# Forget-gate mixer: decay rows broadcast straight from SBUF, gate bias loaded early, log-sigmoid chain reordered on the Vector and Scalar engines

A Trainium2 kernel in raw Bass, reviewed for correctness before it was run.

## The reference

~~~python
import math
import jax, jax.numpy as jnp
from jax import lax
import numpy as np
D_MODEL = 1024
BATCH = 1
SEQ = 512
DEPTH = 2
DEC_BATCH = 1
DEC_SEQ = 32
PAST_LEN = 256
CHUNK = 64
HEAD_DIM = 64
H_A = 8
H_B = 4
H_C = 16
D_A = H_A * HEAD_DIM
D_B = H_B * 2 * HEAD_DIM
D_C = H_C * HEAD_DIM
IN_AB = 3 * D_A + 3 * D_B
IN_C = 3 * D_C + H_C
A_LEFT_CHUNKS = 8
A_PAST = A_LEFT_CHUNKS * CHUNK
A_BAND = A_PAST + CHUNK
REL_CLIP = 128
D_FF = 2816
N_SUB = 3
MACARON_W = 0.5
Q_BLOCK = 128
EPS = 1e-6
NEG_INF = -1e30
FORGET_BIAS_INIT = 3.0
ATTN_SCALE = HEAD_DIM ** -0.5
kernel_name = 'hybrid_chunk_stream_encoder_step'
def _rmsnorm(x, g):
    x32 = x.astype(jnp.float32)
    y = x32 * lax.rsqrt(jnp.mean(x32 * x32, axis=-1, keepdims=True) + EPS)
    return (y * g.astype(jnp.float32)).astype(x.dtype)
def _swiglu(h, wg, wu, wd):
    return (jax.nn.silu(h @ wg) * (h @ wu)) @ wd
def _alibi_slopes(n):
    return jnp.asarray([2.0 ** (-8.0 * (i + 1) / n) for i in range(n)], jnp.float32)
def _lambda_init(li):
    return 0.8 - 0.6 * math.exp(-0.3 * li)
def _ada(c, w, b):
    mod = jax.nn.silu(c) @ w + b
    return mod.reshape(c.shape[0], N_SUB, 3, c.shape[-1])
def _sub_in(x, mod, i, g_pre):
    return _rmsnorm(x, g_pre) * (1.0 + mod[:, i, 1][:, None]) + mod[:, i, 0][:, None]
def _sub_out(x, mod, i, g_post, out, res_w):
    return x + res_w * (1.0 + mod[:, i, 2][:, None]) * _rmsnorm(out, g_post)
def _blocks(a):
    b, s = a.shape[:2]
    return jnp.moveaxis(a.reshape((b, s // Q_BLOCK, Q_BLOCK) + a.shape[2:]), 1, 0)
def _unblocks(a):
    a = jnp.moveaxis(a, 0, 1)
    return a.reshape((a.shape[0], a.shape[1] * a.shape[2]) + a.shape[3:])
def _band(a):
    b, s = a.shape[:2]
    nc = s // CHUNK
    ap = jnp.pad(a, ((0, 0), (A_PAST, 0), (0, 0), (0, 0)))
    ac = ap.reshape((b, nc + A_LEFT_CHUNKS, CHUNK) + a.shape[2:])
    return jnp.concatenate([ac[:, j:j + nc] for j in range(A_LEFT_CHUNKS + 1)], axis=2)
def _chunk_relpos_core(q, k, v, q_pos, k_pos, valid, table):
    rel = jnp.clip(q_pos[:, None] - k_pos[None, :], -REL_CLIP, REL_CLIP) + REL_CLIP
    bias = table.astype(jnp.float32)[:, rel]
    s = jnp.einsum('bcqhd,bckhd->bchqk', q, k).astype(jnp.float32) * ATTN_SCALE + bias[None, None]
    s = jnp.where(valid[None, :, None, None, :], s, NEG_INF)
    p = jax.nn.softmax(s, axis=-1).astype(v.dtype)
    return jnp.einsum('bchqk,bckhd->bcqhd', p, v)
def _diff_core(q, k, v, q_pos, k_pos, lam, slopes):
    s = jnp.einsum('bqhid,bkhid->bhiqk', q, k).astype(jnp.float32) * ATTN_SCALE
    dist = jnp.abs(q_pos[:, None] - k_pos[None, :]).astype(jnp.float32)
    s = s - slopes[None, :, None, None, None] * dist[None, None, None]
    vis = (k_pos[None, :] // CHUNK) <= (q_pos[:, None] // CHUNK)
    s = jnp.where(vis, s, NEG_INF)
    p = jax.nn.softmax(s, axis=-1)
    attn = (p[:, :, 0] - lam * p[:, :, 1]).astype(v.dtype)
    return jnp.einsum('bhqk,bkhd->bqhd', attn, v)
def _forget_core(q, k, v, dq, dk, q_pos, k_pos):
    s = jnp.einsum('bqhd,bkhd->bhqk', q, k).astype(jnp.float32) * ATTN_SCALE
    s = s + jnp.swapaxes(dq, 1, 2)[..., :, None] - jnp.swapaxes(dk, 1, 2)[..., None, :]
    s = jnp.where(k_pos[None, :] <= q_pos[:, None], s, NEG_INF)
    p = jax.nn.softmax(s, axis=-1).astype(v.dtype)
    return jnp.einsum('bhqk,bkhd->bqhd', p, v)
def _mixer_ab(h, w_in, w_out, relpos, lam_vec, subln, lam_init, cache):
    bsz, t = h.shape[:2]
    proj = h @ w_in
    qa, ka, va, qb, kb, vb = jnp.split(
        proj, [D_A, 2 * D_A, 3 * D_A, 3 * D_A + D_B, 3 * D_A + 2 * D_B], axis=-1)
    qa = qa.reshape(bsz, t, H_A, HEAD_DIM)
    ka = ka.reshape(bsz, t, H_A, HEAD_DIM)
    va = va.reshape(bsz, t, H_A, HEAD_DIM)
    qb = qb.reshape(bsz, t, H_B, 2, HEAD_DIM)
    kb = kb.reshape(bsz, t, H_B, 2 * HEAD_DIM)
    vb = vb.reshape(bsz, t, H_B, 2 * HEAD_DIM)
    lv = lam_vec.astype(jnp.float32)
    lam = jnp.exp(jnp.sum(lv[0] * lv[1])) - jnp.exp(jnp.sum(lv[2] * lv[3])) + lam_init
    slopes = _alibi_slopes(H_B)
    if cache is None:
        nc = t // CHUNK
        valid = (jnp.arange(nc)[:, None] * CHUNK - A_PAST + jnp.arange(A_BAND)[None, :]) >= 0
        out_a = _chunk_relpos_core(qa.reshape(bsz, nc, CHUNK, H_A, HEAD_DIM), _band(ka), _band(va),
                                   A_PAST + jnp.arange(CHUNK), jnp.arange(A_BAND), valid, relpos)
        pos = jnp.arange(t)
        kb4 = kb.reshape(bsz, t, H_B, 2, HEAD_DIM)
        out_b = _unblocks(lax.map(lambda xs: _diff_core(xs[0], kb4, vb, xs[1], pos, lam, slopes),
                                  (_blocks(qb), pos.reshape(-1, Q_BLOCK))))
        w = min(A_PAST, t)
        new = (ka[:, t - w:], va[:, t - w:], kb, vb)
    else:
        cak, cav, cbk, cbv = cache
        past = cbk.shape[1]
        w = cak.shape[1]
        q_pos = past + jnp.arange(t)
        k_pos_a = jnp.concatenate([past - w + jnp.arange(w), q_pos])
        ka_all = jnp.concatenate([cak, ka], axis=1)[:, None]
        va_all = jnp.concatenate([cav, va], axis=1)[:, None]
        out_a = _chunk_relpos_core(qa[:, None], ka_all, va_all, q_pos, k_pos_a,
                                   jnp.ones((1, w + t), dtype=bool), relpos)
        kb_all = jnp.concatenate([cbk, kb], axis=1).reshape(bsz, past + t, H_B, 2, HEAD_DIM)
        vb_all = jnp.concatenate([cbv, vb], axis=1)
        out_b = _diff_core(qb, kb_all, vb_all, q_pos, jnp.arange(past + t), lam, slopes)
        new = (ka, va, kb, vb)
    out_a = out_a.reshape(bsz, t, D_A)
    out_b = (_rmsnorm(out_b, subln) * (1.0 - lam_init)).reshape(bsz, t, D_B)
    return jnp.concatenate([out_a, out_b], axis=-1) @ w_out, new
def _mixer_c(h, w_in, b_f, w_out, cache):
    bsz, t = h.shape[:2]
    proj = h @ w_in
    q, k, v, fl = jnp.split(proj, [D_C, 2 * D_C, 3 * D_C], axis=-1)
    q = q.reshape(bsz, t, H_C, HEAD_DIM)
    k = k.reshape(bsz, t, H_C, HEAD_DIM)
    v = v.reshape(bsz, t, H_C, HEAD_DIM)
    logf = jax.nn.log_sigmoid(fl.astype(jnp.float32) + b_f.astype(jnp.float32))
    if cache is None:
        dcum = jnp.cumsum(logf, axis=1)
        pos = jnp.arange(t)
        out = _unblocks(lax.map(lambda xs: _forget_core(xs[0], k, v, xs[1], dcum, xs[2], pos),
                                (_blocks(q), _blocks(dcum), pos.reshape(-1, Q_BLOCK))))
    else:
        ck, cv, clf = cache
        past = ck.shape[1]
        dpast = jnp.cumsum(clf.astype(jnp.float32), axis=1)
        dpast = dpast - dpast[:, -1:]
        dq = jnp.cumsum(logf, axis=1)
        out = _forget_core(q, jnp.concatenate([ck, k], axis=1), jnp.concatenate([cv, v], axis=1),
                           dq, jnp.concatenate([dpast, dq], axis=1),
                           past + jnp.arange(t), jnp.arange(past + t))
    return out.reshape(bsz, t, D_C) @ w_out, (k, v, logf)
def setup_inputs(seed: int = 0) -> dict:
    key = jax.random.key(seed)
    ks = jax.random.split(key, 32)
    n_even = (DEPTH + 1) // 2
    n_odd = DEPTH // 2
    a_win = min(A_PAST, PAST_LEN)
    def nrm(k, shape, s):
        return jax.random.normal(k, shape, jnp.float32) * s
    return {
        'x_prompt': nrm(ks[0], (BATCH, SEQ, D_MODEL), 1.0),
        'x_sample': nrm(ks[1], (DEC_BATCH, DEC_SEQ, D_MODEL), 1.0),
        'c_prompt': nrm(ks[2], (BATCH, D_MODEL), 1.0),
        'c_sample': nrm(ks[3], (DEC_BATCH, D_MODEL), 1.0),
        'cache_a_k': nrm(ks[4], (n_even, DEC_BATCH, a_win, H_A, HEAD_DIM), 1.0),
        'cache_a_v': nrm(ks[5], (n_even, DEC_BATCH, a_win, H_A, HEAD_DIM), 1.0),
        'cache_b_k': nrm(ks[6], (n_even, DEC_BATCH, PAST_LEN, H_B, 2 * HEAD_DIM), 1.0),
        'cache_b_v': nrm(ks[7], (n_even, DEC_BATCH, PAST_LEN, H_B, 2 * HEAD_DIM), 1.0),
        'cache_c_k': nrm(ks[8], (n_odd, DEC_BATCH, PAST_LEN, H_C, HEAD_DIM), 1.0),
        'cache_c_v': nrm(ks[9], (n_odd, DEC_BATCH, PAST_LEN, H_C, HEAD_DIM), 1.0),
        'cache_c_logf': jax.nn.log_sigmoid(FORGET_BIAS_INIT + nrm(ks[10], (n_odd, DEC_BATCH, PAST_LEN, H_C), 1.0)),
        'w_ada': nrm(ks[11], (DEPTH, D_MODEL, 3 * N_SUB * D_MODEL), 0.1 * D_MODEL ** -0.5),
        'b_ada': nrm(ks[12], (DEPTH, 3 * N_SUB * D_MODEL), 0.02),
        'norm_pre': 1.0 + nrm(ks[13], (DEPTH, N_SUB, D_MODEL), 0.05),
        'norm_post': 1.0 + nrm(ks[14], (DEPTH, N_SUB, D_MODEL), 0.05),
        'ffn_w_gate': nrm(ks[15], (DEPTH, 2, D_MODEL, D_FF), D_MODEL ** -0.5),
        'ffn_w_up': nrm(ks[16], (DEPTH, 2, D_MODEL, D_FF), D_MODEL ** -0.5),
        'ffn_w_down': nrm(ks[17], (DEPTH, 2, D_FF, D_MODEL), D_FF ** -0.5),
        'w_in_ab': nrm(ks[18], (n_even, D_MODEL, IN_AB), D_MODEL ** -0.5),
        'w_out_ab': nrm(ks[19], (n_even, D_A + D_B, D_MODEL), (D_A + D_B) ** -0.5),
        'relpos_a': nrm(ks[20], (n_even, H_A, 2 * REL_CLIP + 1), 0.2),
        'lambda_b': nrm(ks[21], (n_even, 4, HEAD_DIM), 0.1),
        'subln_b': 1.0 + nrm(ks[22], (n_even, 2 * HEAD_DIM), 0.05),
        'w_in_c': nrm(ks[23], (n_odd, D_MODEL, IN_C), D_MODEL ** -0.5),
        'b_f': FORGET_BIAS_INIT + nrm(ks[24], (n_odd, H_C), 0.5),
        'w_out_c': nrm(ks[25], (n_odd, D_C, D_MODEL), D_C ** -0.5),
    }
def reference(x_prompt, x_sample, c_prompt, c_sample,
              cache_a_k, cache_a_v, cache_b_k, cache_b_v, cache_c_k, cache_c_v, cache_c_logf,
              w_ada, b_ada, norm_pre, norm_post, ffn_w_gate, ffn_w_up, ffn_w_down,
              w_in_ab, w_out_ab, relpos_a, lambda_b, subln_b, w_in_c, b_f, w_out_c):
    def run(x, c, sample):
        a_k, a_v, b_k, b_v, c_k, c_v, c_lf = [], [], [], [], [], [], []
        for li in range(DEPTH):
            mod = _ada(c, w_ada[li], b_ada[li])
            h = _sub_in(x, mod, 0, norm_pre[li, 0])
            x = _sub_out(x, mod, 0, norm_post[li, 0],
                         _swiglu(h, ffn_w_gate[li, 0], ffn_w_up[li, 0], ffn_w_down[li, 0]), MACARON_W)
            h = _sub_in(x, mod, 1, norm_pre[li, 1])
            j = li // 2
            if li % 2 == 0:
                cache = (cache_a_k[j], cache_a_v[j], cache_b_k[j], cache_b_v[j]) if sample else None
                out, new = _mixer_ab(h, w_in_ab[j], w_out_ab[j], relpos_a[j], lambda_b[j], subln_b[j],
                                     _lambda_init(li), cache)
                a_k.append(new[0]); a_v.append(new[1]); b_k.append(new[2]); b_v.append(new[3])
            else:
                cache = (cache_c_k[j], cache_c_v[j], cache_c_logf[j]) if sample else None
                out, new = _mixer_c(h, w_in_c[j], b_f[j], w_out_c[j], cache)
                c_k.append(new[0]); c_v.append(new[1]); c_lf.append(new[2])
            x = _sub_out(x, mod, 1, norm_post[li, 1], out, 1.0)
            h = _sub_in(x, mod, 2, norm_pre[li, 2])
            x = _sub_out(x, mod, 2, norm_post[li, 2],
                         _swiglu(h, ffn_w_gate[li, 1], ffn_w_up[li, 1], ffn_w_down[li, 1]), MACARON_W)
        return (x, jnp.stack(a_k), jnp.stack(a_v), jnp.stack(b_k), jnp.stack(b_v),
                jnp.stack(c_k), jnp.stack(c_v), jnp.stack(c_lf))
    y_prompt, p_a_k, p_a_v, p_b_k, p_b_v, p_c_k, p_c_v, p_c_logf = run(x_prompt, c_prompt, False)
    y_sample, s_a_k, s_a_v, s_b_k, s_b_v, s_c_k, s_c_v, s_c_logf = run(x_sample, c_sample, True)
    return (y_prompt, y_sample,
            p_a_k, p_a_v, p_b_k, p_b_v, p_c_k, p_c_v, p_c_logf,
            s_a_k, s_a_v, s_b_k, s_b_v, s_c_k, s_c_v, s_c_logf)
_drawn_inputs = setup_inputs
def setup_inputs(seed=0):
    import zlib
    import numpy as np
    out = dict(_drawn_inputs(seed))
    spreads = {}
    factors = {'relpos_a': 2.927}
    for name, (base, spread) in spreads.items():
        noise = np.random.default_rng([zlib.crc32(name.encode()), seed]).standard_normal(out[name].shape)
        drawn = base * np.exp(spread * noise) if base else spread * noise
        out[name] = __import__('jax').numpy.asarray(drawn.astype(out[name].dtype))
    for name, factor in factors.items():
        out[name] = (out[name] * factor).astype(out[name].dtype)
    return out
~~~

## The kernel before

This version passed the check below.

Parts that the change does not touch are left out, as marked.

~~~python
from contextlib import ExitStack
import numpy as np
import concourse.bass as bass
from concourse import mybir
F32 = mybir.dt.float32
F32R = mybir.dt.float32r
I32 = mybir.dt.int32
ALU = mybir.AluOpType
ACT = mybir.ActivationFunctionType
AX = mybir.AxisListType
P = 128
DM = 1024
KT = DM // P
SEQ, DEC, PAST = 512, 32, 256
TOK = SEQ + DEC
HALF = TOK // 2
NG = 4
GT = HALF // NG
QT = SEQ // P
D_FF = 2816
FT = D_FF // P
HD = 64
REL = 128
NSUB = 6
EPS = 1e-6
NEG = -1e30
LAM_INIT = 0.2
PSLOTS = 4
NRAW, NREG = 4, 3
KIND = ["ffn", "ab", "ffn", "ffn", "c", "ffn"]
JOB = 512
JOB_U = 4
JB = JOB // P
START = (0, 2, 1, 3)
NJOB = 2 * 9 * DM // JOB
HEAD = 3
OUT_PART = {"ab": {1: ((0, 0),), 2: ((0, 1),), 4: ((0, 2),), 5: ((0, 3),), 7: ((0, 4),), 8: ((0, 5),), 10: ((0, 6),),
                   11: ((1, 0),), 12: ((1, 1),), 13: ((1, 2),), 14: ((1, 3), (1, 4)), 15: ((1, 5), (1, 6))},
            "c": {s: ((s // 7, s % 7),) for s in range(14)}}
OUT_LAST = {"ab": 3, "c": 6}
DCH = ((0, 8), (8, 7), (15, 7))
ONCE = {"ffn": 6, "ab": 2, "c": 2}
POOL_X = [(6, 7)] * 6
APART = {"ffn": (7,), "ab": (6, 7), "c": (6, 7)}
NORM_V = [(0, 1)] * 5 + [(0, 1, 2, 3)]
FL_DECAY = 15
STEPS = 14
LIN_STEPS = 12
SCORE_STEPS = {0: 2, 2: 2, 4: 4, 8: 2}
TURN_STEPS = {"a": (4, 8, 11), "c": (4, 8, 11), "b": (5, 9, 11), None: (4, 8, 11)}
GU_JOBS = {0: {f: 4 + i for i, f in enumerate((4, 6, 8, 10, 12, 14, 16, 18))},
# ... lines 52 to 54 left out
DN_JOBS = {0: {4 * i: 12 + i for i in range(4)}, 2: {5 * i: 22 + i for i in range(3)},
           3: {5 * i: 31 + i for i in range(3)}, 5: {}}
JOB_ORDER = list(START) + list(range(4, NJOB))
JOB_POS = {n: i for i, n in enumerate(JOB_ORDER)}
ITEMS = 2 * HEAD + FT - HEAD
# ... lines 60 to 178 left out
def program(nc, ins, outs):
    (x_prompt, x_sample, c_prompt, c_sample, ca_k, ca_v, cb_k, cb_v, cc_k, cc_v, cc_logf,
     w_ada, b_ada, norm_pre, norm_post, ffn_wg, ffn_wu, ffn_wd, w_in_ab, w_out_ab, relpos,
     lambda_b, subln_b, w_in_c, b_f, w_out_c) = ins
    (y_p, y_s, pa_k, pa_v, pb_k, pb_v, pc_k, pc_v, pc_lf, sa_k, sa_v, sb_k, sb_v, sc_k, sc_v, sc_lf) = outs
    ws = plan()
    U = ws.units
    def colblocks(w):
        return w.rearrange("(k p) (f n) -> f p k n", p=P, n=P)
    ada_d = [w_ada[l].rearrange("(u k p) (c n) -> c u p k n", p=P, n=JOB, k=2) for l in range(2)]
    gate_d = {j: colblocks(ffn_wg[j // 3, (j % 3) // 2]) for j in (0, 2, 3, 5)}
    up_d = {j: colblocks(ffn_wu[j // 3, (j % 3) // 2]) for j in (0, 2, 3, 5)}
    down_d = {j: colblocks(ffn_wd[j // 3, (j % 3) // 2]) for j in (0, 2, 3, 5)}
    inab_d = colblocks(w_in_ab[0])
    outab_d = colblocks(w_out_ab[0])
    inc_d = colblocks(w_in_c[0][:, 0:3 * DM])
    wfl_d = w_in_c[0][:, 3 * DM:3 * DM + 16].rearrange("(k p) n -> p k n", p=P)
    outc_d = colblocks(w_out_c[0])
    rel_rows = nc.dram_tensor("rel_rows", (8, 384), F32, kind="Internal").ap()
    rel_scratch = nc.dram_tensor("rel_scratch", (8, P, 384), F32, kind="Internal").ap()
    dec_scratch = nc.dram_tensor("decay_scratch", (16, SEQ + PAST + DEC), F32, kind="Internal").ap()
    def job_d(n, u):
        layer, job = divmod(n, NJOB // 2)
        return ada_d[layer][job, u]
    def tokcols(prompt, sample):
        p = prompt.rearrange("(t q) (f n) -> f q t n", q=P, n=P)
        s = sample.rearrange("q (f n) -> f q n", n=P)
        return p, s
    def flat(a):
        return a[0, 0].rearrange("t h d -> t (h d)")
    kv_out = {"a": (tokcols(flat(pa_k), flat(sa_k)), tokcols(flat(pa_v), flat(sa_v))),
              "b": (tokcols(flat(pb_k), flat(sb_k)), tokcols(flat(pb_v), flat(sb_v))),
              "c": (tokcols(flat(pc_k), flat(sc_k)), tokcols(flat(pc_v), flat(sc_v)))}
    cache_in = {n: [flat(a).rearrange("(t q) (f n) -> f q t n", q=P, n=P) for a in kv]
                for n, kv in (("a", (ca_k, ca_v)), ("b", (cb_k, cb_v)), ("c", (cc_k, cc_v)))}
    with ExitStack() as ctx:
        def sem(name):
            return ctx.enter_context(nc.semaphore(name))
# ... lines 217 to 251 left out
        causal = sb("causal", [P, P])
        eps = sb("eps", [P, 1])
        zero = sb("zero", [P, 1])
        warm = sb("warm", [P, 2 * NSUB])
        silu_c = sb("silu_c", [P, KT, 2])
        norms = sb("norms", [P, 2, NSUB, KT])
        ada_b = sb("ada_b", [P, 2, 9 * KT])
        co_scale = sb("co_scale", [P, 2, KT, 2])
        co_shift = sb("co_shift", [P, 2, KT, 2])
        co_gate = sb("co_gate", [P, 2, KT, 2])
        co_tmp = sb("co_tmp", [P, JB, 2])
        neg_max = sb("neg_max", [P, 10])
        row_sum = sb("row_sum", [P, 10])
        row_inv = sb("row_inv", [P, 10])
        neg_slope = sb("neg_slope", [P, 4])
        lam = sb("lam", [P, 8])
        sub_g = sb("sub_g", [P, P])
        b_sq = sb("b_sq", [P, 4, QT + 1])
        b_warm = sb("b_warm", [P, 1])
        f_hl = sb("f_hl", [P, 2, KT, 16], F32R)
        union = cursor[0]
        act_hi = sb("act_hi", [P, FT, TOK], F32R)
        act_lo = sb("act_lo", [P, FT, TOK], F32R)
        end = cursor[0]
        assert end <= nc.sbuf_usable_end, (end, nc.sbuf_usable_end)
        slot_hi = {("r", i): w_hi[:, i] for i in range(NREG)}
        slot_lo = {("r", i): w_lo[:, i] for i in range(NREG)}
        def slots(kind, n, at, cols=P):
            for i in range(n):
                hl = sb_at(f"{kind}_slot{i}", [P, 2, KT, cols], F32R, at + i * size([1, 2, KT, cols]))
                slot_hi[kind, i], slot_lo[kind, i] = hl[:, 0], hl[:, 1]
# ... lines 283 to 325 left out
        cv_nat = sb("cv_nat", [P, 2, 2, P])
        ckT = sb("ckT", [P, 2, PAST])
        probs = sb("probs", [P, PSLOTS, SEQ])
        probsT = sb("probsT", [P, 2, QT, P])
        o_nat = sb("o_nat", [P, 2, P])
        inv_t = sb("inv_t", [P, 2, P])
        mixer_top = cursor[0]
        rel_bias = sb("rel_bias", [P, 8, 2 * P])
        dist = sb("dist", [P, SEQ])
        b_nat = sb("b_nat", [P, 4, QT + 1, P])
        assert cursor[0] <= nc.sbuf_usable_end, (cursor[0], end)
        dist_i = sb_at("dist_i", [P, SEQ], I32, mixer_top + 8 * 1024 + 2048)
        cursor[0] = mixer_top
        dk_b = sb("dk_b", [P, 2, 2, SEQ + PAST + DEC])
        dqT = sb("dqT", [P, QT + 1, 16])
        lf_nat = sb("lf_nat", [P, QT + 1, 16])
        clf_nat = sb("clf_nat", [P, 2, 16])
        bf_col = sb("bf_col", [16, 1])
        logf = sb("logf", [16, TOK])
        decay = sb("decay", [16, SEQ + PAST + DEC])
        assert cursor[0] <= nc.sbuf_usable_end, (cursor[0], end)
        z_t = sb_at("z_t", [16, TOK], F32, mixer_top)
        e_t = sb_at("e_t", [16, TOK], F32, mixer_top + 2176)
        u_t = sb_at("u_t", [16, TOK], F32, mixer_top + 2 * 2176)
        l_t = sb_at("l_t", [16, TOK], F32, mixer_top + 3 * 2176)
        ones16 = sb_at("ones16", [16, TOK], F32, mixer_top + 4 * 2176)
        lin = ctx.enter_context(nc.psum_tensor("lin", [P, 4, 512], F32))
        ps_s = ctx.enter_context(nc.psum_tensor("ps_s", [P, 2, 512], F32))
        ps_t = ctx.enter_context(nc.psum_tensor("ps_t", [P, 512], F32))
        ps_o = ctx.enter_context(nc.psum_tensor("ps_o", [P, 512], F32))
# ... lines 356 to 361 left out
        def groups(a):
            return ((0, slice(0, HALF)),) if a == 0 else ((0, slice(HALF, SEQ)), (1, slice(SEQ, TOK)))
        def two(ap):
            return ap.rearrange("p (a n) -> p a n", a=2)
        def stat(b):
# ... lines 367 to 450 left out
        b_std = sem("b_std")
        b_inv = sem("b_inv")
        b_scaled = sem("b_scaled")
        rel_done = sem("rel_done")
        rel_dram = sem("rel_dram")
        rel_spread = sem("rel_spread")
        rel_loaded = sem("rel_loaded")
        lam_landed = sem("lam_landed")
        lam_done = sem("lam_done")
        fl_done = sem("fl_done")
        fl_act = sem("fl_act")
        fl_in = sem("fl_in")
        fl_ps = sem("fl_ps")
        fl_dram = sem("fl_dram")
        dk_in = [sem(f"dk_in{k}") for k in range(2)]
        masked = sem("masked")
        settled = sem("settled")
        nat_a = sem("nat_a")
        nat_ps = sem("nat_ps")
        nat_v = sem("nat_v")
        stored = sem("stored")
        block = ctx.enter_context(nc.Block())
        def mixer_counts(kind):
            c = [dict(s=0, tr=0, pv=0, ot=0, inv=0, comb=0) for _ in range(10)]
            for st in range(9):
                n = dict(c[st])
# ... lines 477 to 494 left out
        class Stage:
# ... lines 496 to 507 left out
            def ev(self):
                return off[self.kind]["ev"] + (3 + 3 * self.st if self.st else 3)
            def tile_of(self, p_off):
                p = self.st + p_off
                return p // 2 if self.kind == "ab" else p
# ... lines 513 to 593 left out
        def _(sp):
# ... lines 595 to 634 left out
            for j, kind in enumerate(KIND):
                if kind == "ffn":
                    for f in range(FT):
# ... lines 638 to 642 left out
                        if j == 0 and f == 3:
                            sp.wait_ge(rel_dram, 32)
                            sp.dma_start(rel_scratch[:, :, :], rel_rows.rearrange("h (o n) -> h o n", o=1)
                                         .broadcast_to([8, P, 384])).then_inc(rel_spread, 16)
                    for m, c in down_units():
                        k0, tiles = DCH[c]
                        load(("d", j, m, c), down_d[j][m, :, k0:k0 + tiles, :])
                        load_ada()
                else:
                    if kind == "c":
                        load(("f", j), wfl_d, 16)
                    for st in range(8):
# ... lines 655 to 659 left out
                        if kind == "ab" and st == 0:
                            sp.wait_ge(rel_spread, 16)
                            sp.wait_ge(unit_done, ws.after(("d", 0, 7, 2)))
                            for hd in range(8):
                                src = bass.AP(rel_scratch.tensor, 384 * P * hd + P - 1, [[384 - 1, P], [1, 2 * P]])
                                sp.dma_start(rel_bias[:, hd, :], src).then_inc(rel_loaded, 16)
                    for m in range(KT):
                        load(("o", j, m), (outab_d if kind == "ab" else outc_d)[m])
# ... lines 668 to 680 left out
        def _(pool):
# ... lines 682 to 684 left out
            nc.gpsimd.memset(causal[:], 0.0).then_inc(pool_const, 1)
            nc.gpsimd.memset(eps[:], EPS).then_inc(pool_const, 1)
            nc.gpsimd.memset(zero[:], 0.0).then_inc(pool_const, 1)
            nc.gpsimd.memset(sel[:], 0.0).then_inc(pool_const, 1)
# ... lines 689 to 691 left out
            nc.gpsimd.affine_select(out=ident[:], in_=ident[:], compare_op=ALU.not_equal, fill=1.0, base=0,
                                    pattern=[[-1, P]], channel_multiplier=1).then_inc(pool_const, 1)
            nc.gpsimd.affine_select(out=causal[:], in_=causal[:], compare_op=ALU.is_ge, fill=NEG, base=0,
                                    pattern=[[-1, P]], channel_multiplier=1).then_inc(pool_const, 1)
            for g in range(2):
                pool.wait_ge(pool_const, 12 + g)
                nc.gpsimd.memset(sel[HD * g:HD * g + HD, g:g + 1], 1.0).then_inc(pool_const, 1)
            pool.wait_ge(pool_const, 14)
            pool.dma_start(lam_in[:].rearrange("p a d -> p (a d)"),
                           lambda_b[0].rearrange("(o a) d -> o (a d)", o=1).broadcast_to([P, 4 * HD])).then_inc(lam_landed, 16)
            pool.dma_start(sub_g[:], subln_b[0:1, :].broadcast_to([P, P])).then_inc(lam_landed, 16)
            pool.dma_start(rel_in[:], relpos[0]).then_inc(rel_dram, 16)
            def cross(j, m, a):
                n = last_before(j, m, a)
                xs, ys, total = x[:, m, half(a)], y[:, m, half(a)], sums[:, a, 2, :]
                pool.wait_ge(y_done, n + 1)
                if m == 0:
                    nc.gpsimd.tensor_tensor(total, xs, ys, ALU.mult).then_inc(xy_added, 1)
                    return
                pool.wait_ge(xy_added, n - 1)
                q, b = slot_before(j, a, m)
                if q in APART[KIND[j]]:
                    pool.wait_ge(mean_done, 2 + 2 * j + b + 1)
                product = nc.gpsimd.tensor_tensor(xy[:, half(n % 2)], xs, ys, ALU.mult)
                if m in APART[KIND[j]]:
                    product.then_inc(xy_added, 1)
# ... lines 718 to 721 left out
                pool.wait_ge(xy_added, n)
                nc.gpsimd.tensor_tensor(total, total, xy[:, half(n % 2)], ALU.add).then_inc(xy_added, 1)
            xy_n = [0]
            def norm_y(j, a, tiles):
# ... lines 726 to 770 left out
                norm_y(j, 1, range(2, KT))
                add_x(j, 1, (6, 7))
            def kv(st):
                if st.st < 8:
                    n = who(st.kind, st.st)
                    pool.wait_ge(pv_done, st.at("pv"))
                    settle(pool)
                    pool.dma_start(ck_nat[:, st.new], cache_in[n][0][st.tile_of(0)]).then_inc(cache_k[st.new], 16)
                    pool.dma_start(cv_nat[:, st.new], cache_in[n][1][st.tile_of(0)]).then_inc(cache_v[st.new], 16)
                    if n == "c":
                        if st.st == 0:
                            pool.wait_ge(fl_done, FL_DECAY)
                            pool.dma_start(dec_scratch[:, :], decay[:]).then_inc(fl_dram, 16)
                            pool.wait_ge(fl_dram, 16)
                        for hh in range(2):
                            pool.dma_start(dk_b[:, st.new, hh, :],
                                           dec_rows[2 * st.tile_of(0) + hh].broadcast_to([P, SEQ + PAST + DEC])
                                           ).then_inc(dk_in[st.new], 16)
                    pool.wait_ge(tr_out, st.at("tr") + (counts[st.kind][st.st + 1]["tr"] - counts[st.kind][st.st]["tr"]))
                    settle(pool)
                    for src, (dp, ds) in zip((k_nat, v_nat), kv_out[n]):
                        pool.dma_start(dp[st.tile_of(0)], src[:, st.new, 0:QT, :]).then_inc(kv_stored[st.new], 16)
                        pool.dma_start(ds[st.tile_of(0)], src[0:DEC, st.new, QT, :]).then_inc(kv_stored[st.new], 16)
            dec_rows = dec_scratch.rearrange("h (o n) -> h o n", o=1)
            pool.wait_ge(rel_done, 2)
            pool.dma_start(rel_rows[:, :], rel_rev[:]).then_inc(rel_dram, 16)
            for j, kind in enumerate(KIND):
                if kind == "ffn":
                    if j + 1 < NSUB:
                        ffn_end(j)
                    else:
                        last_end(j)
                    continue
                pool.wait_ge(unit_done, ws.after(("d", j - 1, 7, 2)))
                if kind == "ab":
                    nc.gpsimd.iota(dist_i[:], pattern=[[-1, SEQ]], base=SEQ - P, channel_multiplier=1)\
                        .then_inc(pool_const, 1)
                else:
                    pool.dma_start(clf_nat[:], cc_logf[0, 0].rearrange("(t q) h -> q t h", q=P)).then_inc(fl_in, 16)
                    pool.dma_start(bf_col[:], b_f.rearrange("a h -> h a")).then_inc(fl_in, 16)
                stages(kv, kind)
                if kind == "c":
                    pool.wait_ge(fl_act, 4)
                    pool.dma_start(pc_lf[0, 0].rearrange("(t q) h -> q t h", q=P), lf_nat[:, 0:QT, :]).then_inc(lf_stored, 16)
                    pool.dma_start(sc_lf[0, 0], lf_nat[0:DEC, QT, :]).then_inc(lf_stored, 16)
                mixer_end(j)
        @block.tensor
        def _(pe):
            steps = [0]
            def out_part(j, m, k):
                u = U["o", j, m]
                if k == 0:
# ... lines 823 to 938 left out
            def head_bank(j, kind, a, i, name):
# ... lines 940 to 955 left out
                elif k is None:
                    pe.wait_ge(fl_done, 1)
                else:
                    pe.wait_ge(kv_evac, Stage(kind, 0).ev() - 3 + k + 1)
# ... lines 960 to 1053 left out
            def stage(st):
# ... lines 1055 to 1171 left out
                def pair_values(n):
# ... lines 1173 to 1179 left out
                    for b in range(blocks):
                        for hh in (0, 1):
                            hs = slice(HD * hh, HD * hh + HD)
                            if t < QT:
                                lhs, rhs = v_nat[:, par, b, hs], probsT[:, hh, b, :]
                            elif b < 2:
                                lhs, rhs = cv_nat[:, par, b, hs], probsT[:, hh, b, 0:DEC]
                            else:
                                lhs, rhs = v_nat[0:DEC, par, QT, hs], probsT[0:DEC, hh, b, 0:DEC]
                            m = nc.tensor.matmul(ps_o[hs, c], lhs, rhs, start=b == 0, stop=b == blocks - 1)
                    m.then_inc(pv_done, 1)
                def turn_normed(hd, out, out_dec):
                    pe.wait_ge(b_scaled, hd + 1)
                    if hd == 0:
                        pe.wait_ge(kv_evac, evs)
                    else:
                        pe.wait_ge(o_lo_done, 20 + 2 * hd)
                    for t in range(QT):
                        m = nc.tensor.transpose(out[:, t * P:(t + 1) * P], b_nat[:, hd, t, :], ident[:])
                    m.then_inc(ot_ps, 1)
                    nc.tensor.transpose(out_dec, b_nat[0:DEC, hd, QT, :], ident[0:DEC, 0:DEC]).then_inc(ot_ps, 1)
                if st.st == 0:
                    head(st.j, st.kind)
                    if st.kind == "c":
                        pe.wait_ge(var_done, 2 * st.j + 2)
                        pe.wait_ge(fl_in, 32)
                        for t in range(2):
                            m = nc.tensor.transpose(ps_s[0:16, 0, t * P:(t + 1) * P], clf_nat[:, t, :], ident[:])
                        m.then_inc(fl_ps, 1)
                    for i in range(3):
                        turn(i)
                    return
                for s in range(STEPS + 2):
                    if st.new is not None and s < LIN_STEPS:
                        lin_chunk(s, 0)
                        lin_chunk(s, 1)
                    if st.st == 8:
                        for m, k in OUT_PART[st.kind].get(s, ()):
# ... lines 1218 to 1242 left out
            for j, kind in enumerate(KIND):
# ... lines 1244 to 1249 left out
                else:
                    def turn_forget():
                        pe.wait_ge(fl_done, FL_DECAY)
                        for t in range(QT + 1):
                            m = nc.tensor.transpose(ps_s[0:rows(t), 0, 16 * t:16 * t + 16],
# ... lines 1255 to 1282 left out
        def _(act):
# ... lines 1284 to 1327 left out
            def std_out(j, a):
                act.wait_ge(mean_done, 2 + 2 * j + a + 1)
                if a == 0 and KIND[j] == "ffn":
                    act.wait_ge(job_summed, len(jobs_by(j)))
                nc.scalar.activation(root[:, a, 0, :], stat(0), ACT.Sqrt, bias=eps[:, 0:1]).then_inc(std_done, 1)
            def jobs_by(j):
                return list(START) + [n for q in range(j + 1) if q in GU_JOBS for n in
                                      list(GU_JOBS[q].values()) + list(DN_JOBS[q].values())]
            def std_x(j, a):
                act.wait_ge(var_done, 2 + 2 * j + a + 1)
                nc.scalar.activation(root[:, a, 1, :], mean_c[:, a, :], ACT.Sqrt, bias=eps[:, 0:1]).then_inc(std_done, 1)
            def rstd_out(j, a):
                act.wait_ge(spread_done, rstd_at(j, a, 1))
# ... lines 1341 to 1349 left out
            def gate(j, i):
# ... lines 1351 to 1355 left out
                elif j > 0:
                    act.wait_ge(mean_done, 2 + 2 * j)
                nc.scalar.activation(hidden_work(i), gate_out(i, False), ACT.Silu).then_inc(gate_read, 1)
            def act_part(j, i):
                base = ITEMS * ffn_index(j)
# ... lines 1361 to 1523 left out
            for a in (0, 1):
                act.wait_ge(var_done, a + 1)
                nc.scalar.activation(root[:, a, 1, :], mean_c[:, a, :], ACT.Sqrt, bias=eps[:, 0:1]).then_inc(std_done, 1)
            hidden(0, 0, range(0, 4))
            split(("g", 0, 0))
# ... lines 1529 to 1533 left out
                    evac(k, 0)
                hidden(j, 1, range(KT))
                if st.kind == "c":
                    forget_act()
                for k in range(3):
                    evac(k, 1)
                split(("q", j, 1, 0))
                for i in range(3):
                    empty_turn(i)
            def forget_act():
                act.wait_ge(fl_done, 3)
                nc.scalar.activation(e_t[:], e_t[:], ACT.Exp).then_inc(fl_act, 1)
                act.wait_ge(fl_done, 4)
                nc.scalar.activation(l_t[:], u_t[:], ACT.Ln).then_inc(fl_act, 1)
            def stage(st):
                order, att = st.order, st.att
                plan_t = tr_plan(st)
                def evac(k, a=None):
                    halves = (0, 1) if a is None else (a,)
                    act.wait_ge(unit_done, ws.count[("q", st.j, st.st, k), halves[-1]])
                    dst = (kT[:, st.new, :], vT[:], qT[:, st.new, :])[k]
                    src = pair((0, 1, 0)[k]) if a is None else bank((0, 2, 3)[k])
                    nc.scalar.activation(two(dst) if a is None else dst[:, half(a)], src, ACT.Copy,
                                         scale=HD ** -0.5 if k == 2 else 1.0).then_inc(kv_evac, 1)
                def empty_turn(i):
# ... lines 1559 to 1595 left out
                def out_hi(q):
                    t = order[2 * q][0]
                    r = rows(t)
                    act.wait_ge(o_read, st.at("pv") + q + 1)
                    nc.scalar.activation(o_hi[:, st.tile_of(-1), t * P:t * P + r], o_nat[:, q % 2, 0:r], ACT.Copy)\
                        .then_inc(o_hi_done, 1)
                def b_square(q):
                    t = order[2 * q][0]
                    r = rows(t)
                    act.wait_ge(o_read, st.at("pv") + q + 1)
                    act.wait_ge(b_sq_done, 5 * st.tile_of(-1) + q)
                    nc.scalar.activation(o_nat[0:r, 0, :], b_nat[0:r, st.tile_of(-1), t, :], ACT.Square,
                                         accum_out=b_sq[0:r, st.tile_of(-1), t:t + 1]).then_inc(b_sq_done, 1)
                if st.st == 0:
                    first_stage(st, evac, empty_turn)
                    return
                lag = 3 if att == "b" else 2
                if st.kind == "ab" and st.st == 7:
                    b_root(0, 3)
                for s in range(STEPS + 2):
                    if att == "b" and st.st == 8 and s in (0, 2, 4):
                        normed_hi(s // 2, lin[:, 2, :], lin[:, 3, 0:DEC])
                    if att == "b" and st.st == 8 and s == 13:
                        nc.scalar.activation(b_warm[:, 0:1], eps[:, 0:1], ACT.Sqrt)
                    if st.new is not None:
                        if s == 12 and att == "b":
                            empty_turn(2)
                        if s in (4, 8, 12):
                            evac(s // 4 - 1)
                        if s == 12 and att != "b":
                            empty_turn(2)
                    if st.st == 8 and s in (3, 6):
                        split(("o", st.j, s // 3))
                    if st.st == 8 and s == 11:
                        act.wait_ge(s_ps, st.at("s") + 10)
                        split(("o", st.j, 3))
# ... lines 1632 to 1648 left out
            def b_root(h0, h1):
                act.wait_ge(b_sq_done, 5 * h1)
                act.wait_ge(b_inv, 1)
                heads = b_sq[:, h0:h1, :].rearrange("p h t -> p (h t)")
                nc.scalar.activation(heads, heads, ACT.Sqrt, scale=1.0 / P, bias=eps[:, 0:1]).then_inc(b_std, 1)
            def normed_hi(hd, src, src_dec):
                act.wait_ge(ot_ps, 2 * hd + 1)
                nc.scalar.activation(o_hi[:, 4 + hd, 0:SEQ], src, ACT.Copy).then_inc(o_hi_done, 1)
                act.wait_ge(ot_ps, 2 * hd + 2)
                nc.scalar.activation(o_hi[:, 4 + hd, SEQ:TOK], src_dec, ACT.Copy).then_inc(o_hi_done, 1)
            def empty_forget():
                for n, (dst, k) in enumerate(((lf_nat, 0), (dqT, 1))):
# ... lines 1661 to 1680 left out
        def _(dve):
            def split(name):
# ... lines 1683 to 1685 left out
                nc.vector.tensor_tensor(w_all(w_l, u["tiles"]), raw_all(u, w_l),
                                        w_all(w_h, u["tiles"]).bitcast(F32), ALU.subtract).then_inc(lo_done, 1)
            halves_split = [0]
            def half_split(u, part):
# ... lines 1690 to 1722 left out
            def fold(nth):
                dve.wait_ge(acc_step, 16 * nth + 16)
                step(nc.vector.tensor_tensor(acc[0:HD, 0, :], acc[0:HD, 0, :], acc[HD:P, 0, :], ALU.add))
                nc.vector.tensor_tensor(acc[HD:P, 0, :], acc[0:HD, 1, :], acc[HD:P, 1, :], ALU.add).then_inc(acc_folded, 1)
            def coefs(n):
                j, kind, tiles = coef_of(n)
# ... lines 1729 to 1735 left out
                if kind == 0:
                    nc.vector.tensor_tensor(co_shift[:, par, tiles, :], src, bias, ALU.add).then_inc(job_coef, 1)
                    return
                step(nc.vector.tensor_tensor(co_tmp[:], src, bias, ALU.add))
# ... lines 1740 to 1746 left out
                if KIND[j] == "ffn":
                    nc.vector.tensor_scalar(g, g, 0.5, None, ALU.mult).then_inc(job_coef, 1)
                else:
                    dve.sem_inc(job_coef, 1)
# ... lines 1751 to 1758 left out
            def invert(count, a, n):
                dve.wait_ge(std_done, count)
                nc.vector.reciprocal(root[:, a, n, :], root[:, a, n, :]).then_inc(root_done, 1)
            var_n = [0]
            def var(ins):
# ... lines 1764 to 1828 left out
            def product(j, i):
# ... lines 1830 to 1832 left out
                dve.wait_ge(unit_done, ws.count[("u", j, f), halves[-1]])
                nc.vector.tensor_tensor(hidden_work(i), hidden_work(i), gate_out(i, True), ALU.mult).then_inc(prod_done, 1)
            def act_low(j, i):
                base = ITEMS * ffn_index(j)
# ... lines 1837 to 2021 left out
            lam_p = xy[:, 0:2 * HD].rearrange("p (a d) -> p a d", a=2)
            nc.vector.tensor_tensor(lam_p, lam_in[:, 0:4:2, :], lam_in[:, 1:4:2, :], ALU.mult).then_inc(lam_done, 1)
            dve.wait_ge(lam_done, 1)
            nc.vector.tensor_reduce(lam[:, 0:2], lam_p, AX.X, ALU.add).then_inc(lam_done, 1)
            dve.wait_ge(mean_done, 2)
            for a in (0, 1):
# ... lines 2028 to 2070 left out
            def stage(st):
# ... lines 2072 to 2111 left out
                def invert(j):
                    r = rows(order[j][0])
                    dve.wait_ge(exp_done, st.at("s") + j + 1)
                    nc.vector.reciprocal(row_inv[0:r, j:j + 1], row_sum[0:r, j:j + 1]).then_inc(inv_done, 1)
                    if att == "b" or j % 2 == 0:
                        return
# ... lines 2118 to 2120 left out
                    nc.vector.tensor_copy(inv_wide[0:r, n % 2, :].rearrange("p (h d) -> p h d", h=2),
                                          pair.broadcast_to([r, 2, HD])).then_inc(inv_spread, 1)
                def combine(q):
                    t = order[2 * q][0]
# ... lines 2125 to 2127 left out
                    nc.vector.tensor_scalar(probs[0:r, b, 0:n], probs[0:r, b, 0:n], row_inv[0:r, 2 * q + 1:2 * q + 2],
                                            lam[0:r, 7:8], ALU.mult, ALU.mult).then_inc(comb_half, 1)
                    dve.wait_ge(comb_half, st.at("comb") + q + 1)
                    nc.vector.scalar_tensor_tensor(probs[0:r, a, 0:n], probs[0:r, a, 0:n], row_inv[0:r, 2 * q:2 * q + 1],
                                                   probs[0:r, b, 0:n], ALU.mult, ALU.add).then_inc(comb_done, 1)
                def take(q):
                    t = order[2 * q][0]
# ... lines 2135 to 2141 left out
                    nc.vector.tensor_tensor(o_nat[:, q % 2, 0:r], ps_o[:, (q % 2) * P:(q % 2) * P + r],
                                            inv_t[:, q % 2, 0:r], ALU.mult).then_inc(o_read, 1)
                def out_lo(q):
                    t = order[2 * q][0]
# ... lines 2146 to 2148 left out
                    nc.vector.tensor_tensor(o_lo[:, st.tile_of(-1), c], o_nat[:, q % 2, 0:r],
                                            o_hi[:, st.tile_of(-1), c].bitcast(F32), ALU.subtract).then_inc(o_lo_done, 1)
                if st.st == 0:
                    first_stage(st)
# ... lines 2153 to 2180 left out
            def b_inverse(h0, h1):
                heads = b_sq[:, h0:h1, :].rearrange("p h t -> p (h t)")
                dve.wait_ge(b_std, 1 + h0 // 3)
                nc.vector.reciprocal(heads, heads).then_inc(b_inv, 1)
                dve.wait_ge(b_inv, 2 + h0 // 3)
            def b_scale(hd, t):
                r = rows(t)
                i = nc.vector.scalar_tensor_tensor(b_nat[0:r, hd, t, :], b_nat[0:r, hd, t, :], b_sq[0:r, hd, t:t + 1],
                                                   sub_g[0:r, :], ALU.mult, ALU.mult)
                if t == QT:
                    i.then_inc(b_scaled, 1)
            def normed_lo(hd, src, src_dec):
                dve.wait_ge(o_hi_done, 20 + 2 * hd + 1)
                nc.vector.tensor_tensor(o_lo[:, 4 + hd, 0:SEQ], src, o_hi[:, 4 + hd, 0:SEQ].bitcast(F32),
                                        ALU.subtract).then_inc(o_lo_done, 1)
                dve.wait_ge(o_hi_done, 20 + 2 * hd + 2)
                nc.vector.tensor_tensor(o_lo[:, 4 + hd, SEQ:TOK], src_dec, o_hi[:, 4 + hd, SEQ:TOK].bitcast(F32),
                                        ALU.subtract).then_inc(o_lo_done, 1)
            def forget_gate():
                count = [0]
                def fl(ins, wait=True):
                    count[0] += 1
                    ins.then_inc(fl_done, 1)
                    if wait:
                        dve.wait_ge(fl_done, count[0])
                def logits(a):
                    dve.wait_ge(fl_in, 32)
                    dve.wait_ge(unit_done, ws.count[("f", 4), a])
                    fl(nc.vector.tensor_scalar(z_t[:, half(a)], lin[0:16, 1, 0:HALF], bf_col[:, 0:1], None, ALU.add))
                new_root(3, 1)
                logits(0)
                second_half(4)
                logits(1)
                fl(nc.vector.scalar_tensor_tensor(e_t[:], z_t[:], -1.0, z_t[:], ALU.mult, ALU.min))
                dve.wait_ge(fl_act, 1)
                fl(nc.vector.tensor_scalar(u_t[:], e_t[:], 1.0, None, ALU.add))
                fl(nc.vector.scalar_tensor_tensor(logf[:], u_t[:], -1.0, e_t[:], ALU.add, ALU.subtract))
                dve.wait_ge(fl_act, 2)
                fl(nc.vector.reciprocal(u_t[:], u_t[:]))
                fl(nc.vector.tensor_tensor(logf[:], logf[:], u_t[:], ALU.mult))
                fl(nc.vector.tensor_tensor(l_t[:], l_t[:], logf[:], ALU.subtract))
                fl(nc.vector.scalar_tensor_tensor(logf[:], z_t[:], 0.0, l_t[:], ALU.min, ALU.subtract))
                fl(nc.vector.memset(ones16[:], 1.0))
                fl(nc.vector.tensor_tensor_scan(decay[:, 0:SEQ], ones16[:, 0:SEQ], logf[:, 0:SEQ], 0.0,
                                                ALU.mult, ALU.add), False)
                fl(nc.vector.tensor_tensor_scan(decay[:, SEQ + PAST:], ones16[:, 0:DEC], logf[:, SEQ:TOK], 0.0,
                                                ALU.mult, ALU.add), False)
                dve.wait_ge(fl_ps, 1)
                fl(nc.vector.tensor_tensor_scan(decay[:, SEQ:SEQ + PAST], ones16[:, 0:PAST], ps_s[0:16, 0, 0:PAST], 0.0,
                                                ALU.mult, ALU.add))
                fl(nc.vector.tensor_copy(l_t[:, 0:1], decay[:, SEQ + PAST - 1:SEQ + PAST]))
                fl(nc.vector.tensor_scalar(decay[:, SEQ:SEQ + PAST], decay[:, SEQ:SEQ + PAST], l_t[:, 0:1], None,
                                           ALU.subtract))
                assert count[0] == FL_DECAY
            for j, kind in enumerate(KIND):
# ... lines 2236 to 2251 left out
_INS = ["x_prompt", "x_sample", "c_prompt", "c_sample", "cache_a_k", "cache_a_v", "cache_b_k", "cache_b_v",
# ... lines 2253 to 2255 left out
_OUTS = [(1, SEQ, DM), (1, DEC, DM),
# ... lines 2257 to 2260 left out
def kernel(**inputs):
# ... lines 2262 to 2265 left out
    for name in _INS:
        a = np.ascontiguousarray(inputs[name])
        arrays[f"in_{name}"] = a
        ins.append(nc.dram_tensor(f"in_{name}", a.shape, mybir.dt.from_np(a.dtype), kind="ExternalInput").ap())
    outs = [nc.dram_tensor(f"out_{i}", shape, F32, kind="ExternalOutput").ap() for i, shape in enumerate(_OUTS)]
# ... lines 2271 to 2274 left out
~~~

## The change

The change shortens the start of the forgetting-attention mixer. The decay table no longer goes through a DRAM scratch: each head's row is broadcast by DMA from its SBUF partition into `dk_b`. The gate bias is loaded once at kernel start into a persistent column that replaces `b_warm`. The log-sigmoid arithmetic is rearranged so that the reciprocal, the rounding correction and the `min` run on the Vector engine while the Scalar engine computes the logarithm.

~~~diff
--- before.py
+++ after.py
@@ -195,9 +195,8 @@
     wfl_d = w_in_c[0][:, 3 * DM:3 * DM + 16].rearrange("(k p) n -> p k n", p=P)
     outc_d = colblocks(w_out_c[0])
     rel_rows = nc.dram_tensor("rel_rows", (8, 384), F32, kind="Internal").ap()
     rel_scratch = nc.dram_tensor("rel_scratch", (8, P, 384), F32, kind="Internal").ap()
-    dec_scratch = nc.dram_tensor("decay_scratch", (16, SEQ + PAST + DEC), F32, kind="Internal").ap()
     def job_d(n, u):
         layer, job = divmod(n, NJOB // 2)
         return ada_d[layer][job, u]
     def tokcols(prompt, sample):
@@ -266,9 +265,9 @@
         neg_slope = sb("neg_slope", [P, 4])
         lam = sb("lam", [P, 8])
         sub_g = sb("sub_g", [P, P])
         b_sq = sb("b_sq", [P, 4, QT + 1])
-        b_warm = sb("b_warm", [P, 1])
+        bf_col = sb("bf_col", [16, 1])
         f_hl = sb("f_hl", [P, 2, KT, 16], F32R)
         union = cursor[0]
         act_hi = sb("act_hi", [P, FT, TOK], F32R)
         act_lo = sb("act_lo", [P, FT, TOK], F32R)
@@ -339,9 +338,8 @@
         dk_b = sb("dk_b", [P, 2, 2, SEQ + PAST + DEC])
         dqT = sb("dqT", [P, QT + 1, 16])
         lf_nat = sb("lf_nat", [P, QT + 1, 16])
         clf_nat = sb("clf_nat", [P, 2, 16])
-        bf_col = sb("bf_col", [16, 1])
         logf = sb("logf", [16, TOK])
         decay = sb("decay", [16, SEQ + PAST + DEC])
         assert cursor[0] <= nc.sbuf_usable_end, (cursor[0], end)
         z_t = sb_at("z_t", [16, TOK], F32, mixer_top)
@@ -459,10 +457,10 @@
         lam_done = sem("lam_done")
         fl_done = sem("fl_done")
         fl_act = sem("fl_act")
         fl_in = sem("fl_in")
+        bf_in = sem("bf_in")
         fl_ps = sem("fl_ps")
-        fl_dram = sem("fl_dram")
         dk_in = [sem(f"dk_in{k}") for k in range(2)]
         masked = sem("masked")
         settled = sem("settled")
         nat_a = sem("nat_a")
@@ -700,8 +698,9 @@
             pool.dma_start(lam_in[:].rearrange("p a d -> p (a d)"),
                            lambda_b[0].rearrange("(o a) d -> o (a d)", o=1).broadcast_to([P, 4 * HD])).then_inc(lam_landed, 16)
             pool.dma_start(sub_g[:], subln_b[0:1, :].broadcast_to([P, P])).then_inc(lam_landed, 16)
             pool.dma_start(rel_in[:], relpos[0]).then_inc(rel_dram, 16)
+            pool.dma_start(bf_col[:], b_f.rearrange("a h -> h a")).then_inc(bf_in, 16)
             def cross(j, m, a):
                 n = last_before(j, m, a)
                 xs, ys, total = x[:, m, half(a)], y[:, m, half(a)], sums[:, a, 2, :]
                 pool.wait_ge(y_done, n + 1)
@@ -779,20 +778,18 @@
                     pool.dma_start(cv_nat[:, st.new], cache_in[n][1][st.tile_of(0)]).then_inc(cache_v[st.new], 16)
                     if n == "c":
                         if st.st == 0:
                             pool.wait_ge(fl_done, FL_DECAY)
-                            pool.dma_start(dec_scratch[:, :], decay[:]).then_inc(fl_dram, 16)
-                            pool.wait_ge(fl_dram, 16)
                         for hh in range(2):
+                            hd = 2 * st.tile_of(0) + hh
                             pool.dma_start(dk_b[:, st.new, hh, :],
-                                           dec_rows[2 * st.tile_of(0) + hh].broadcast_to([P, SEQ + PAST + DEC])
+                                           decay[hd:hd + 1, :].rearrange("p (o n) -> p o n", o=1).broadcast_to([1, P, SEQ + PAST + DEC])
                                            ).then_inc(dk_in[st.new], 16)
                     pool.wait_ge(tr_out, st.at("tr") + (counts[st.kind][st.st + 1]["tr"] - counts[st.kind][st.st]["tr"]))
                     settle(pool)
                     for src, (dp, ds) in zip((k_nat, v_nat), kv_out[n]):
                         pool.dma_start(dp[st.tile_of(0)], src[:, st.new, 0:QT, :]).then_inc(kv_stored[st.new], 16)
                         pool.dma_start(ds[st.tile_of(0)], src[0:DEC, st.new, QT, :]).then_inc(kv_stored[st.new], 16)
-            dec_rows = dec_scratch.rearrange("h (o n) -> h o n", o=1)
             pool.wait_ge(rel_done, 2)
             pool.dma_start(rel_rows[:, :], rel_rev[:]).then_inc(rel_dram, 16)
             for j, kind in enumerate(KIND):
                 if kind == "ffn":
@@ -806,9 +803,8 @@
                     nc.gpsimd.iota(dist_i[:], pattern=[[-1, SEQ]], base=SEQ - P, channel_multiplier=1)\
                         .then_inc(pool_const, 1)
                 else:
                     pool.dma_start(clf_nat[:], cc_logf[0, 0].rearrange("(t q) h -> q t h", q=P)).then_inc(fl_in, 16)
-                    pool.dma_start(bf_col[:], b_f.rearrange("a h -> h a")).then_inc(fl_in, 16)
                 stages(kv, kind)
                 if kind == "c":
                     pool.wait_ge(fl_act, 4)
                     pool.dma_start(pc_lf[0, 0].rearrange("(t q) h -> q t h", q=P), lf_nat[:, 0:QT, :]).then_inc(lf_stored, 16)
@@ -1201,9 +1197,9 @@
                 if st.st == 0:
                     head(st.j, st.kind)
                     if st.kind == "c":
                         pe.wait_ge(var_done, 2 * st.j + 2)
-                        pe.wait_ge(fl_in, 32)
+                        pe.wait_ge(fl_in, 16)
                         for t in range(2):
                             m = nc.tensor.transpose(ps_s[0:16, 0, t * P:(t + 1) * P], clf_nat[:, t, :], ident[:])
                         m.then_inc(fl_ps, 1)
                     for i in range(3):
@@ -1542,9 +1538,9 @@
                     empty_turn(i)
             def forget_act():
                 act.wait_ge(fl_done, 3)
                 nc.scalar.activation(e_t[:], e_t[:], ACT.Exp).then_inc(fl_act, 1)
-                act.wait_ge(fl_done, 4)
+                act.wait_ge(fl_done, 5)
                 nc.scalar.activation(l_t[:], u_t[:], ACT.Ln).then_inc(fl_act, 1)
             def stage(st):
                 order, att = st.order, st.att
                 plan_t = tr_plan(st)
@@ -1615,9 +1611,9 @@
                 for s in range(STEPS + 2):
                     if att == "b" and st.st == 8 and s in (0, 2, 4):
                         normed_hi(s // 2, lin[:, 2, :], lin[:, 3, 0:DEC])
                     if att == "b" and st.st == 8 and s == 13:
-                        nc.scalar.activation(b_warm[:, 0:1], eps[:, 0:1], ACT.Sqrt)
+                        nc.scalar.activation(warm[:, 2:3], eps[:, 0:1], ACT.Sqrt)
                     if st.new is not None:
                         if s == 12 and att == "b":
                             empty_turn(2)
                         if s in (4, 8, 12):
@@ -2203,25 +2199,25 @@
                     ins.then_inc(fl_done, 1)
                     if wait:
                         dve.wait_ge(fl_done, count[0])
                 def logits(a):
-                    dve.wait_ge(fl_in, 32)
+                    dve.wait_ge(bf_in, 16)
                     dve.wait_ge(unit_done, ws.count[("f", 4), a])
                     fl(nc.vector.tensor_scalar(z_t[:, half(a)], lin[0:16, 1, 0:HALF], bf_col[:, 0:1], None, ALU.add))
                 new_root(3, 1)
                 logits(0)
                 second_half(4)
                 logits(1)
                 fl(nc.vector.scalar_tensor_tensor(e_t[:], z_t[:], -1.0, z_t[:], ALU.mult, ALU.min))
+                fl(nc.vector.memset(ones16[:], 1.0), False)
                 dve.wait_ge(fl_act, 1)
                 fl(nc.vector.tensor_scalar(u_t[:], e_t[:], 1.0, None, ALU.add))
-                fl(nc.vector.scalar_tensor_tensor(logf[:], u_t[:], -1.0, e_t[:], ALU.add, ALU.subtract))
+                fl(nc.vector.scalar_tensor_tensor(logf[:], u_t[:], -1.0, e_t[:], ALU.add, ALU.subtract), False)
+                fl(nc.vector.reciprocal(e_t[:], u_t[:]))
+                fl(nc.vector.tensor_tensor(e_t[:], e_t[:], logf[:], ALU.mult))
+                fl(nc.vector.scalar_tensor_tensor(z_t[:], z_t[:], 0.0, e_t[:], ALU.min, ALU.add))
                 dve.wait_ge(fl_act, 2)
-                fl(nc.vector.reciprocal(u_t[:], u_t[:]))
-                fl(nc.vector.tensor_tensor(logf[:], logf[:], u_t[:], ALU.mult))
-                fl(nc.vector.tensor_tensor(l_t[:], l_t[:], logf[:], ALU.subtract))
-                fl(nc.vector.scalar_tensor_tensor(logf[:], z_t[:], 0.0, l_t[:], ALU.min, ALU.subtract))
-                fl(nc.vector.memset(ones16[:], 1.0))
+                fl(nc.vector.tensor_tensor(logf[:], z_t[:], l_t[:], ALU.subtract))
                 fl(nc.vector.tensor_tensor_scan(decay[:, 0:SEQ], ones16[:, 0:SEQ], logf[:, 0:SEQ], 0.0,
                                                 ALU.mult, ALU.add), False)
                 fl(nc.vector.tensor_tensor_scan(decay[:, SEQ + PAST:], ones16[:, 0:DEC], logf[:, SEQ:TOK], 0.0,
                                                 ALU.mult, ALU.add), False)
~~~

## The check

The check is the build for the chip, then a run in the instruction-level simulator with its race detector on. The run must end, and the outputs must be finite and agree with the reference within bounds. The ways it can end:

A. it passes
B. a data race: two accesses to the same memory (SBUF, PSUM or DRAM) that nothing orders, a PSUM bank conflict among them
C. a semaphore race: a wait that different increments can meet, or an increment or clear that is not ordered with a wait and can change what the wait sees
D. deadlock or hang: instructions wait on each other for ever, whether the build finds the cycle, the simulator stops, or the run times out
E. NaN or inf turns up in an output or on the way
F. wrong values: finite, but they differ from the reference by more than the check allows
G. a read of memory that was never written or still holds another tile's data, or an access out of bounds
H. the build refuses the kernel: no space, an operand or instruction that the hardware rules do not allow, or a check of the builder such as low-precision accumulation
I. the chip stops the program with an error

## The review, before the run

**`fl_done` counts.** The new order is:
- logits 1 and 2, `e_t` 3, `ones16` memset 4, `u_t` 5
- rounding term in `logf` 6, reciprocal 7, product 8, `z_t` 9, final `logf` 10
- scans 11 to 13, copy 14, subtract 15

This meets `assert count[0] == FL_DECAY`. ACT's Exp waits for 3 and its Ln now waits for 5, which is `u_t`. All increments come from DVE in order, so `fl_done` ≥ 5 also covers the unwaited memset. The visible PE wait on 1 keeps its meaning.

**ACT against DVE.** Ln reads `u_t` while DVE works. The reciprocal now writes `e_t`, not `u_t`, so it does not touch Ln's input. Exp on `e_t` is closed by `dve.wait_ge(fl_act, 1)`. `l_t` is read only after `fl_act` reaches 2. No wait cycle appears.

**DVE against itself.** The rounding term reads `e_t` and passes `False`. The next instruction, `nc.vector.reciprocal(e_t[:], u_t[:])`, overwrites `e_t` with no wait between. This is a write after read on one in-order engine. The reciprocal does not read `logf`, so there is no read after write here. The product that reads both comes after the wait for 7, which covers 6 and 7.

On the chip the earlier instruction's reads precede the later one's writes. The Trainium skill's VectorE page reports stale data for same-engine read after write, not for this order. A detector that demands a semaphore for every same-engine conflict would still report it. Elsewhere the kernel guards comparable cases, such as the discarded output in `b_square` and the `xy` halves in `cross`.

**`fl_in` and `bf_in`.** `fl_in` now receives one DMA, 16, and PE waits for 16. `bf_in` receives 16 once and DVE waits for 16. DVE loses the indirect ordering through Pool's `unit_done` wait. It still waits on `ws.count[("f", 4), a]`, which follows the previous FFN's down units on PE, so writing `z_t` over the old activations is ordered.

**Space.** `bf_col` takes the 4 bytes per partition that `b_warm` held. The mixer area only shrinks. The number of semaphores is unchanged.

**`dk_b` over the temporaries.** `dk_b` takes 2·2·800·4 = 12800 bytes. `z_t` through `ones16` end at 5·2176 = 10880 inside it. Pool waits for `fl_done` 15 before the first `dk_b` write, and DVE has by then waited for both ACT operations. `ones16` is written earlier than before, but after both `logits` calls, so its region is already free.

**Lifetime of `decay`.** It must now last through stage 7. It lies after `dk_b` and outside the temporaries, and the three scans fill all 800 columns. After `fl_done` 15 its readers are the PE transposes and these DMAs. The consumer of `dk_b` needs `dk_in`, so later FFN writes should follow the last read. The omitted slot layout cannot be checked here.

**The broadcast access pattern.** The source is `[1, P, 800]`, with the partition in dim 0, a zero-step repeat of 128 and a contiguous run. The destination is `[P, 800]`. Element counts and order agree. No later dim steps to another partition, which is the illegal form in the DMA page of the Trainium skill, and a repeated source is allowed there. The ranks differ, however, while every other visible DMA matches shape exactly, so a strict builder could refuse it.

**Numerics.** Old: min(z,0) − (ln u − c). New: (min(z,0) + c) − ln u, with c = ((u−1)−e)/u. They are equal up to fp32 rounding.

**`warm[:, 2:3]`.** Nothing visible reads it. No earlier ACT write to that column is visible.

**Least trusted place:** the unwaited overwrite of `e_t` by the reciprocal, then the rank mismatch of the `dk_b` DMA. The first is safe by in-order reads, and the second is consistent by element order.

A 0.43, B 0.32, C 0.01, D 0.03, E 0.01, F 0.04, G 0.02, H 0.13, I 0.01

Forecast: A

## The result

The version failed with a data race.

~~~text
RaceCondition: Single-core race (core 0)
WRITE(e_t_134) without proper synchronization with prior op READ(e_t_134) which is DVE instruction #1881, but this WRITE is only synchronized with DVE instructions through #1880.
Prior Instruction I-29509 : DVE TensorScalarPtr wait:S[fl_done]>=5 out=[dt.float32@logf_131_set:[[544, 16], [1, 544]]] in=[dt.float32@u_t_135_set:[[544, 16], [1, 544]], -1, dt.float32@e_t_134_set:[[544, 16], [1, 544]]] op0=AluOpType.add reverse0=False op1=AluOpType.subtract reverse1=False apply_transpose=False is_tensor_scalar_addr=False is_scalar_tensor_tensor=True is_tensor_tensor_scan=False negate_second_output=False  update:S[fl_done]++1
Current Instruction I-29510 : DVE Reciprocal out=[dt.float32@e_t_134_set:[[544, 16], [1, 544]]] in=[dt.float32@u_t_135_set:[[544, 16], [1, 544]]]  update:S[fl_done]++1
~~~

## The repair

A later version passed the same check. Against the failing version:

~~~diff
--- before.py
+++ after.py
@@ -2205,19 +2205,19 @@
                     fl(nc.vector.tensor_scalar(z_t[:, half(a)], lin[0:16, 1, 0:HALF], bf_col[:, 0:1], None, ALU.add))
                 new_root(3, 1)
                 logits(0)
                 second_half(4)
                 logits(1)
                 fl(nc.vector.scalar_tensor_tensor(e_t[:], z_t[:], -1.0, z_t[:], ALU.mult, ALU.min))
                 fl(nc.vector.memset(ones16[:], 1.0), False)
                 dve.wait_ge(fl_act, 1)
                 fl(nc.vector.tensor_scalar(u_t[:], e_t[:], 1.0, None, ALU.add))
-                fl(nc.vector.scalar_tensor_tensor(logf[:], u_t[:], -1.0, e_t[:], ALU.add, ALU.subtract), False)
+                fl(nc.vector.scalar_tensor_tensor(logf[:], u_t[:], -1.0, e_t[:], ALU.add, ALU.subtract))
                 fl(nc.vector.reciprocal(e_t[:], u_t[:]))
                 fl(nc.vector.tensor_tensor(e_t[:], e_t[:], logf[:], ALU.mult))
                 fl(nc.vector.scalar_tensor_tensor(z_t[:], z_t[:], 0.0, e_t[:], ALU.min, ALU.add))
                 dve.wait_ge(fl_act, 2)
                 fl(nc.vector.tensor_tensor(logf[:], z_t[:], l_t[:], ALU.subtract))
                 fl(nc.vector.tensor_tensor_scan(decay[:, 0:SEQ], ones16[:, 0:SEQ], logf[:, 0:SEQ], 0.0,
                                                 ALU.mult, ALU.add), False)
                 fl(nc.vector.tensor_tensor_scan(decay[:, SEQ + PAST:], ones16[:, 0:DEC], logf[:, SEQ:TOK], 0.0,
                                                 ALU.mult, ALU.add), False)
~~~

## Why

**The lines.** In `forget_gate` the failing version has:

`fl(nc.vector.scalar_tensor_tensor(logf[:], u_t[:], -1.0, e_t[:], ALU.add, ALU.subtract), False)`
`fl(nc.vector.reciprocal(e_t[:], u_t[:]))`

The first reads `e_t`. The second overwrites all of `e_t`. The `False` tells `fl` to skip `dve.wait_ge(fl_done, count[0])`, so no wait stands between the two.

**Counting.** The `fl` calls give: the two logits 1 and 2, `e_t` 3, the `ones16` memset 4, `u_t` 5, the rounding term in `logf` 6, the reciprocal 7. The wait after `u_t` is for 5. It appears in the message on the rounding term, as `wait:S[fl_done]>=5`. The reciprocal is printed with an update of `fl_done` and no wait.

DVE has therefore waited only for `u_t` when the reciprocal writes. The message says the same: the write is synchronized "through #1880", and the read it conflicts with is "#1881", the next instruction. Reading #1880 as the `u_t` instruction follows from the wait for 5.

The next wait, for 7, comes after the reciprocal. It orders the product behind both instructions, but it is too late for the overwrite. This is a write after read on one engine.

**What the change introduced.** Before the change the rounding term had its wait, and the reciprocal wrote `u_t`, not `e_t`. The change moved the reciprocal's output into `e_t`, which frees it from waiting for ACT's Ln on `u_t`. It also removed the wait in front of it. With the wait kept, the new destination is legal, as the repaired version shows. Skipping the wait while keeping a separate destination for the reciprocal was not run.

**The repair.** It is one line: `False` is dropped from the rounding term. `fl` then emits `dve.wait_ge(fl_done, 6)` before the reciprocal. Only DVE increments in the shown `fl_done` chain, so 6 means the rounding term has completed, including its read of `e_t`. This is a real ordering of the two accesses, not a way around the detector. The counts and `FL_DECAY` do not change, because `fl` counts and increments either way.

**What has nothing to do with it.** The repaired version passed with everything else left in place:
- the unwaited `ones16` memset, whose following instructions up to the wait for 5 do not touch `ones16`;
- the two unwaited scans, which write different columns of `decay`, with later waits covering them;
- the SBUF broadcast into `dk_b`, with a source of rank three against a destination of rank two;
- `bf_in`, the move of `bf_col`, Ln's wait for 5, and the write to `warm`.

**Not settled.** The run stopped at the race, so nothing printed shows whether the failing version's numbers would have been right.

## On a chip

Nothing shown proves harm on a chip: the Trainium skill's VectorE page measures stale data for an unguarded same-engine read after write, and reports no such measurement for a write after read. The reciprocal computes from `u_t` and would have to overtake the earlier instruction's reads of `e_t` to spoil `logf`; whether it can was not run, so only the checker is known to object.

## The review in hindsight

The review found the exact pair, called it the least trusted place, and even wrote that a detector "that demands a semaphore for every same-engine conflict would still report it". It then gave B 0.32 and forecast A.

The step that went wrong is "The first is safe by in-order reads". That judges the chip, while the check includes a race detector, which by its message asks for a wait that covers the earlier read. The claim before it, "the earlier instruction's reads precede the later one's writes", was argued from the engine being in order and from the skill page naming no stale data for this order; no run shown tests it on a chip.

The code pointed the other way. `act.wait_ge(b_sq_done, 5 * st.tile_of(-1) + q)` makes ACT wait for its own earlier work before it writes a scratch output again, a write after write, and the review named that case. In the version before the change, `False` stood only on the first two scans, which have no conflict with each other. The new `False` on the rounding term was the first placed directly before a conflicting write.

The chance on H for the rank mismatch was not borne out: the version was built and simulated as far as the race.

## What to carry to other kernels

When a change drops a wait between two instructions of one engine, compare every input of the first with the output of the second, not only the first's output with the second's inputs. In this check the in-order engine was no defence: a write after read on DVE was reported as a race because the last wait reached only as far as the instruction before the reader. A wait placed after the overwriting instruction does not help. Redirecting an output onto a buffer that the previous instruction still reads calls for a wait on that instruction or an explicit drain first.
